# A change to a kernel

A Trainium2 kernel in raw Bass. Each change is traced through the code before it is run; then its result is given, and at the end why.

## The inputs

From the reference program:

~~~python
D_MODEL = 1024
BATCH = 1
SEQ = 256
DEPTH = 2
BLOCK = 128
A_WIDTH = D_MODEL // 2
A_HEAD_DIM = 64
A_HEADS = A_WIDTH // A_HEAD_DIM
A_KV_HEADS = A_HEADS // 4
WINDOW = 128
B_WIDTH = D_MODEL - A_WIDTH
SSM_GROUP = 16
SSM_GROUPS = B_WIDTH // SSM_GROUP
SSM_STATE = 64
DT_MIN = 0.001
DT_MAX = 0.1
C_WIDTH = D_MODEL
C_HEADS = A_HEADS
C_HEAD_DIM = C_WIDTH // C_HEADS
C_KV_HEADS = C_HEADS // 4
IDX_HEADS = 8
IDX_DIM = 64
TOPK_MAX = 256
NUM_BUCKETS = 32
REL_MAX_DIST = 1024
EPS = 1e-6
NEG_INF = -1e30
EVEN_SPLITS = (A_WIDTH, A_KV_HEADS * A_HEAD_DIM, A_KV_HEADS * A_HEAD_DIM, A_WIDTH, B_WIDTH, B_WIDTH)
ODD_SPLITS = (C_WIDTH, C_KV_HEADS * C_HEAD_DIM, C_KV_HEADS * C_HEAD_DIM, C_WIDTH,
              IDX_HEADS * IDX_DIM, IDX_DIM, IDX_HEADS)
N_EVEN = (DEPTH + 1) // 2
N_ODD = DEPTH // 2
GRID_W = 64
CTX_LEN = 256
N_MIXERS = 2
N_ATTN_LAYERS = (DEPTH + 1) // 2
N_SSM_LAYERS = DEPTH // 2
HEAD_DIM = 64
N_HEADS = D_MODEL // HEAD_DIM
N_KV_HEADS = N_HEADS // 4
def setup_inputs(seed=0):
    out = dict(first_inputs(seed))
    for name, value in second_inputs(seed + 1).items():
        if name != "x":
            out[name + "_2"] = value
    return out
def setup_inputs(seed=0):
    import zlib
    import numpy as np
    out = dict(_drawn_inputs(seed))
    spreads = {}
    factors = {'norm_g': 2.772,
     'ev_q_norm_g': 8.0,
     'ev_k_norm_g': 8.0,
     'ev_sinks': 4.818,
     'ev_ssm_log_dt': 3.976,
     'ev_ssm_a_re': 200.0,
     'ev_ssm_a_im': 4.087,
     'ev_ssm_b_re': 5.222,
     'ev_ssm_b_im': 5.128,
     'ev_ssm_c_re': 5.246,
     'ev_ssm_c_im': 5.494,
     'ev_glu_b': 8.0,
     'od_q_norm_g': 8.0,
     'od_k_norm_g': 8.0,
     'ada_b_2': 3.453,
     'norm_mix_g_2': 2.819,
     'norm_ffn_g_2': 2.704,
     'attn_sinks_2': 64.0,
     'ssm_conv_b_2': 64.0,
     'ssm_D_2': 120.782,
     'ssm_norm_g_2': 23.52}
    for name, (base, spread) in spreads.items():
        noise = np.random.default_rng([zlib.crc32(name.encode()), seed]).standard_normal(out[name].shape)
        drawn = base * np.exp(spread * noise) if base else spread * noise
        out[name] = __import__('jax').numpy.asarray(drawn.astype(out[name].dtype))
    for name, factor in factors.items():
        out[name] = (out[name] * factor).astype(out[name].dtype)
    return out
~~~

## The kernel

This version passes the check below. Parts that the changes do not touch are left out, as marked.

~~~python
import math
from contextlib import ExitStack
import numpy as np
import concourse.bass as bass
from concourse import mybir
F32 = mybir.dt.float32
BF16 = mybir.dt.bfloat16
F32R = mybir.dt.float32r
ACT = mybir.ActivationFunctionType
ALU = mybir.AluOpType
AX_X = mybir.AxisListType.X
P = 128
D = 1024
KT = D // P
L = 256
QT = L // P
# ... lines 17 to 22 left out
OD_HEADS = 8
# ... lines 24 to 26 left out
FT = FF // P
FH = FT // 2
# ... lines 29 to 32 left out
RING = 4
AUX = 3
AT_SCALE = 64 ** -0.5
ROUND = 1.5 * 2.0 ** 23
TWO_PI = 2.0 * math.pi
PI2_A = 6.28125
PI2_B = round((TWO_PI - PI2_A) * 2 ** 20) / 2 ** 20
# ... lines 40 to 54 stand in the diff
AT_PAIRS = AT_HEADS // 2
STEPS = 4
SSM_WHOLE = 3
# ... lines 58 to 63 left out
LIN_TILES = [
    ("ev_in", 18), ("glu", 8), ("ev_out", 8), ("od_ki", 1), ("od_in", 24), ("od_out", 8),
    ("qkv", 12), ("rope_late", 2), ("attn", 3 * AT_HEADS + AT_HEADS // 2), ("w_o", 8), ("ffn0a_in", 2 * FH), ("ffn0a_out", 8), ("ffn0b_in", 2 * FH),
    ("ffn0b_out", 8), ("ssm_dt", 1), ("ssm_in", 48),
    ("ssm_heads", M_HEADS + DT_), ("ssm_out", 8), ("ffn1a_in", 2 * FH), ("ffn1a_out", 8), ("ffn1b_in", 2 * FH), ("ffn1b_out", 8),
]
# ... lines 70 to 76 stand in the diff
    ("xc_tok2", 2), ("states1", 2), ("xc_tok3", 2), ("states2", 2), ("x_tok0", 2), ("states3", 2), ("x_tok1", 2),
    ("added0", 2), ("x_tok2", 2), ("added1", 2), ("x_tok3", 2), ("added2", 2), ("added3", 2),
    ("ssm_heads", M_HEADS + GROUPS), ("y_sums0", 1), ("over_y0", 2), ("y_sums1", 1), ("over_y1", 2), ("norm5", 2), ("norm6", 2),
# ... lines 80 to 95 left out
    def mark(self, ins):
        ins.then_inc(self.sem, 1)
        self.n = self.n + 1
# ... lines 99 to 135 left out
def program(nc, t):
    with ExitStack() as ctx:
# ... lines 138 to 140 left out
        def sig(name):
            if name not in sems:
                sems[name] = ctx.enter_context(nc.semaphore(name))
            return sems[name]
        blocks_of, b = {}, 0
        for name, n, _ in STREAM:
            blocks_of.setdefault(name, []).extend(range(b, b + n))
            b += n
        block_of = {name: blocks[0] for name, blocks in blocks_of.items()}
        lin_of = bases(LIN_TILES)
        aux_of = bases(AUX_TILES)
# ... lines 152 to 156 left out
        ones = sb("ones", [P, P])
# ... lines 158 to 171 left out
        arena, hn = places(("arena", [P, ARENA], F32), ("hn", [P, KT, 2 * L], F32))
        W_UNITS = 4
        hid_split, w_split, hn_hi, _, hn_lo = places(
# ... lines 175 to 177 left out
        _, od_hi, w_split_od = places(
            ("od_start", [P, 20480], F32), ("od_hi", [P, KT, L], F32R), ("w_split_od", [P, W_UNITS, 2, KT * P], F32R))
        od_lo = hn_lo[:, :, L:2 * L]
        _, q1_lo, _, q1_hi = places(
            ("q1_start", [P, 4096], F32), ("q1_lo", [P, KT, L], F32R), ("q1_between", [P, 1024], F32),
            ("q1_hi", [P, KT, L], F32R))
        _, rows_split, heads_split = places(
            ("rows_start", [P, 27648], F32), ("rows_split", [P, 2, L], F32R), ("heads_split", [P, 2 * M_HEADS], F32R))
        _, ssm_places = places(("ssm_start", [P, 18432], F32), ("w_split_ssm", [P, 2, 2, KT * P], F32R))
        _, ssm_place = places(("place_start", [P, 28352], F32), ("w_split_ssm_late", [P, 2, KT * P], F32R))
        w_split_ssm = (ssm_places[:, 0], ssm_places[:, 1], ssm_place)
        w_split_dt, = places(("w_split_dt", [P, 2, KT * 2 * M_HEADS], F32R))
        y_hi, out_b, out_c, _, y_lo, out_a = places(
# ... lines 191 to 194 left out
        lin = ctx.enter_context(nc.psum_tensor("lin", [P, RING, 2 * L], F32))
        aux = ctx.enter_context(nc.psum_tensor("aux", [P, AUX, 2 * L], F32))
# ... lines 197 to 215 left out
        end = mem.at
# ... lines 217 to 253 left out
        small = sb("small", [P, 12, 8])
# ... lines 255 to 261 left out
        q1 = mem.take(OD_HEADS, L)
        k1 = mem.take(2, L)
        v1 = mem.take(2, L)
        gate1 = mem.take(OD_HEADS, L)
# ... lines 266 to 268 left out
        wi = mem.take(QT, OD_HEADS)
        v_tok1 = mem.take(QT, 2 * P)
# ... lines 271 to 274 left out
        lh0 = mem.take(OD_HEADS, P)
        lh1 = mem.take(OD_HEADS, L)
        at = mem.at
        sq1 = mem.take(10, L)
        end = mem.at
        mem.at = at
        pt1 = mem.take(OD_HEADS, 3 * P)
# ... lines 282 to 314 left out
        end = mem.at
# ... lines 316 to 356 left out
        def full(eng, banks, tile, later=0):
            eng.wait_ge(sig(banks + "_full"), later + (lin_count(tile) if banks == "lin" else tile + 1))
        def frees(ins, banks, tile):
            sems_, n = (lin_free, RING) if banks == "lin" else (aux_free, AUX)
            ins.then_inc(sems_[tile % n], 1)
        def taken(eng, banks, tile, turns=0):
            sems_, n = (lin_free, RING) if banks == "lin" else (aux_free, AUX)
            eng.wait_ge(sems_[tile % n], turns + (tile // n + 1))
# ... lines 365 to 371 left out
            return aux[:, tile % AUX, :] if banks == "aux" else lin[:, tile % RING, :]
# ... lines 373 to 393 left out
        for name, n, _ in STREAM:
            first = seen.get(name, 0)
            seen[name] = first + n
            count = len(blocks_of[name])
            for m in range(first, first + n):
# ... lines 399 to 404 left out
                else:
                    stage = {"od_small": "od_ki"}.get(name, name)
                    tiles = dict(LIN_TILES)[stage] // count
                    used.append(("lin_full", lin_count(lin_of[stage] + tiles * (m + 1) - 1)))
# ... lines 409 to 428 left out
        def _(sp):
# ... lines 430 to 432 left out
            for name, n, cols in STREAM:
                first, skip = b0, loaded.get(name, 0)
                b0, loaded[name] = b0 + n, skip + n
                def load(i, k):
# ... lines 437 to 450 left out
                    if b == RING + 2 and name == "ev_in":
                        for dst, const in ((pair[:], "pair"), (qk_g[:], "qk_g"), (sink[:], "sink"), (sc_c[:], "cc"),
# ... lines 453 to 455 left out
                            sp.dma_start(dst, t[const]).then_inc(sig("const_in"), 16)
# ... lines 457 to 495 left out
        def weights_hi(act, name, u):
            parts, w, b = unit(name, u)
            act.wait_ge(w_in[b % RING], 16 * (b // RING + 1))
            before = lin_of[name] + u - chain(name)[2]
            if name == "od_in" and u < W_UNITS:
                before = lin_of["ev_out"] + KT - W_UNITS + u
            if before >= lin_of["ssm_in" if name[:3] == "ssm" else chain(name)[0]]:
                full(act, "lin", before)
            act.activation(parts[:, 0], w, ACT.Copy).then_inc(sig("w_high"), 1)
# ... lines 505 to 516 left out
        def out_weights_hi(act, n):
# ... lines 518 to 524 left out
            act.activation(parts[:, 0], w, ACT.Copy).then_inc(sig("out_high"), 1)
# ... lines 526 to 530 left out
        def _(pool):
# ... lines 532 to 534 left out
            nc.gpsimd.memset(ones[:], 1.0).then_inc(sig("made"), 1)
# ... lines 536 to 546 left out
            pool.wait_ge(sig("w_low"), unit_of["od_in"] + 2)
# ... lines 548 to 553 left out
            for dst, name in ((rope_cs, "rope_cs"), (rope_perm, "rope_perm"), (mask2, "mask2")):
                pool.dma_start(dst, t[name]).then_inc(sig("at_in"), 16)
# ... lines 556 to 559 left out
            for dst, name in ((conv_w, "conv_w"), (ssm_mask, "ssm_mask")):
                pool.dma_start(dst, t[name]).then_inc(sig("ssm_in"), 16)
# ... lines 562 to 565 left out
                taken(pool, "lin", y_tile(n))
# ... lines 567 to 570 left out
        def ada_copies(act, first, n):
            for m in range(first, first + n):
                act.wait_ge(sig("ada_used"), 4 * m + 4)
                if m:
                    act.wait_ge(sig("ada_summed"), m)
                act.activation(ada_sb[:], modp[:, 0:L], ACT.Copy).then_inc(sig("ada_copied"), 1)
        def act_norm(act, k, width, after=None, shift=None, meanwhile=None, before=None, later=None, last=None,
# ... lines 578 to 580 left out
            for kt in range(KT):
# ... lines 582 to 587 left out
                act.activation(hn[:, kt, 0:width], xres[:, kt, 0:width], ACT.Square).then_inc(sig("squares"), 1)
# ... lines 589 to 593 left out
            full(act, "aux", tile)
            n = width // P
            frees(act.activation(rcol[:, 0:n], aux[:, tile % AUX, 0:n], ACT.Sqrt, scale=1.0 / D, bias=eps[:]), "aux",
                  tile)
# ... lines 598 to 612 left out
        def softmax_exps(act, own, layer, logits, stats, sinks):
            for qt in range(QT):
                act.wait_ge(sig(f"maxima{layer}"), qt + 1)
                for h in range(8):
                    ins = act.activation(logits[qt][:, h, :], logits[qt][:, h, :], ACT.Exp,
                                         bias=stats[:, 2 + qt, h:h + 1], accum_out=stats[:, 6 + qt, h:h + 1])
                if sinks:
                    own.mark(ins)
                    ins = act.activation(stats[:, 8 + qt, :], stats[:, 4 + qt, :], ACT.Exp)
                ins.then_inc(sig(f"exps{layer}"), 1)
        head_roots = small[:].rearrange("p a b -> p (a b)")[:, 0:32]
        def roots(act, name, n, scale):
            tile = aux_of[name]
            full(act, "aux", tile)
            frees(act.activation(head_roots[:, 0:n], aux[:, tile % AUX, 0:n], ACT.Sqrt, scale=scale, bias=eps[:]),
                  "aux", tile)
# ... lines 629 to 634 left out
                full(dve, "aux", tile)
# ... lines 636 to 639 left out
                    frees(ins, "aux", tile)
        def copies(act, name, n, src, dst):
            for m in range(n):
                tile = aux_of[name] + m
                full(act, "aux", tile)
                frees(act.activation(dst(m), src(aux[:, tile % AUX]), ACT.Copy), "aux", tile)
# ... lines 646 to 657 left out
                    full(act, "lin", tile)
# ... lines 659 to 661 left out
                          "lin", tile)
                    nth += 1
        def second_block_scalar(act, own):
# ... lines 665 to 688 left out
                    full(act, "lin", tile)
                    frees(act.activation(turned_slot(i, s, n), lin[:, tile % RING, :], ACT.Copy), "lin", tile)
# ... lines 691 to 695 left out
                full(act, "lin", tile)
                frees(act.activation(dst, lin[:, tile % RING, :], ACT.Copy), "lin", tile)
# ... lines 698 to 704 left out
                full(act, "lin", tile)
                frees(act.activation(rope_late[:, n], lin[:, tile % RING, :].rearrange("p (a b) -> p a b", a=2), ACT.Copy),
                      "lin", tile)
# ... lines 708 to 719 left out
            full(act, "lin", turned_tile(AT_PAIRS - 1, 1, 2))
# ... lines 721 to 742 left out
                    taken(act, "lin", tile)
# ... lines 744 to 746 left out
                    full(act, "lin", tile)
                    frees(act.activation(zs[:, n - 32, :], lin[:, tile % RING, 0:L], ACT.Silu), "lin", tile)
# ... lines 749 to 775 left out
            def square_y(n):
                act.wait_ge(sig("y_gated"), n + 1)
                act.activation(y_sq[:, n], ys[:, n], ACT.Square).then_inc(sig("y_squares"), 1)
# ... lines 779 to 784 left out
                    full(act, "aux", cb_tile(g))
                    frees(act.activation(cb[:, g % 2], aux[:, cb_tile(g) % AUX, 0:L], ACT.Copy), "aux", cb_tile(g))
                tile = rows_tile(h)
                full(act, "aux", tile)
                if p >= 3:
                    full(act, "lin", y_tile(p - 3))
# ... lines 791 to 795 left out
                frees(ins, "aux", tile)
# ... lines 797 to 803 left out
                full(act, "aux", tile)
                frees(act.activation(y_roots[half_], aux[:, tile % AUX, 0:L], ACT.Sqrt, scale=1.0 / L, bias=eps[:]), "aux", tile)
# ... lines 806 to 809 left out
            def y_high(kts):
                for kt in kts:
                    y_ready(act, kt)
                    act.activation(y_hi[:, kt], ys[:, kt], ACT.Copy).then_inc(sig("y_high"), 1)
# ... lines 814 to 841 left out
            taken(dve, "aux", tile)
            dve.reciprocal(rcol[:, 0:width // P], rcol[:, 0:width // P]).then_inc(sig("rms"), 1)
            full(dve, "aux", tile + 1)
# ... lines 845 to 865 left out
            frees(dve.tensor_copy(rcol[:, 0:1], rcol[:, 0:1]), "aux", tile + 1)
        def maxima(dve, own, layer, qt, logits, stats, sinks):
# ... lines 868 to 876 left out
            ins.then_inc(sig(f"maxima{layer}"), 1)
        def probabilities(dve, own, layer, logits, stats, sinks):
            for qt, width in ((0, P), (1, L)):
                dve.wait_ge(sig(f"exps{layer}"), qt + 1)
# ... lines 881 to 884 left out
                dve.tensor_tensor(logits[qt], logits[qt], each(share, width), ALU.mult)\
                    .then_inc(sig(f"probs{layer}"), 1)
# ... lines 887 to 889 left out
                full(dve, "aux", tile)
# ... lines 891 to 898 left out
                    in1=add, op0=ALU.mult, op1=ALU.add), "aux", tile)
                if n in (1, 5):
                    for m in range(2 if n == 1 else 3):
                        taken(dve, "aux", tile - m)
                    maxima(dve, own, layer, n // 4, logits, stats, sinks)
        def gated_tile(dve, tile, n, layer, chunk, parts):
            full(dve, "lin", tile)
# ... lines 906 to 910 left out
            frees(ins, "lin", tile)
# ... lines 912 to 916 left out
        def modulated(dve, own, k, width, layer, chunk, nth, first=None, second=None):
# ... lines 918 to 933 left out
                    full(dve, "lin", tile)
                    taken(dve, "lin", tile - 1)
                    product = silu_g[:, nth % 2, 0:width]
                    frees(dve.tensor_tensor(product, lin[:, tile % RING, 0:width], product, ALU.mult), "lin", tile)
# ... lines 938 to 946 left out
            full(dve, "lin", tile)
# ... lines 948 to 959 left out
                                           in1=dst[:, :, 0:L - 1], op0=ALU.mult, op1=ALU.add), "lin", tile)
        def modulations(dve, own, first, n):
            dve.wait_ge(sig("ada_summed"), first + n)
# ... lines 963 to 968 left out
        def second_block_vector(dve, own):
# ... lines 970 to 974 left out
            def pair_maxima(i, j):
# ... lines 976 to 988 left out
                if j > 0:
                    own.link(ins)
                    tiles = slice(0, 2) if j == 1 else slice(2, 4)
                    ins = tt(stat2[:, 3, heads, tiles], stat2[:, 1, heads, tiles], each(nsink2[:, 0, heads], 2), ALU.add)
                ins.then_inc(sig("maxima2"), 1)
            def shares(i, late):
                heads, tiles = slice(2 * i, 2 * i + 2), slice(2 * late, 2 * late + 2)
# ... lines 996 to 1013 left out
                full(dve, "lin", tile)
                own.link(dve.tensor_copy(hn_hi[:, i, :], lin[:, tile % RING, :]))
                frees(tt(out_lo[:, i, :], lin[:, tile % RING, :], hn_hi[:, i, :].bitcast(F32), ALU.subtract), "lin", tile)
# ... lines 1017 to 1090 left out
            full(dve, "lin", tile)
            frees(ts(dt2, lin[0:64, tile % RING, :], dt_cols[:, 0:1], None, ALU.add), "lin", tile)
            taken(dve, "lin", tile)
# ... lines 1094 to 1171 left out
                    full(dve, "aux", tile)
# ... lines 1173 to 1176 left out
                    frees(ins, "aux", tile)
# ... lines 1178 to 1194 left out
                    full(dve, "aux", tile)
# ... lines 1196 to 1198 left out
                    frees(ins, "aux", tile)
# ... lines 1200 to 1207 left out
                full(dve, "lin", tile)
                frees(stt(out=ys[:, n], in0=ys[:, n], scalar=ssm_cols[:, 0, n:n + 1], in1=lin[:, tile % RING, 0:L],
                          op0=ALU.mult, op1=ALU.add), "lin", tile)
# ... lines 1211 to 1217 left out
                    full(dve, "lin", tile)
                    frees(tt(from_start[p % 3][:, h % 2], lin[:, tile % RING, :].rearrange("p (a b) -> p a b", a=2),
                             twice(cm[:, h // 4, :]), ALU.mult), "lin", tile)
                for h in pair:
                    taken(dve, "aux", rows_tile(h))
# ... lines 1223 to 1225 left out
                taken(dve, "aux", cb_tile(p // 2))
# ... lines 1227 to 1234 left out
                    full(dve, "aux", tile)
# ... lines 1236 to 1238 left out
                        frees(ins, "aux", tile)
# ... lines 1240 to 1268 left out
        def _(act):
            own = Count(act, sig("act_own"))
            for dst, name in ((relb, "relb"), (hot, "hot")):
                act.dma_start(dst, t[name]).then_inc(sig("rel_in"), 16)
# ... lines 1273 to 1285 left out
            act.activation(par[:, 3, :], par[:, 0, :], ACT.Exp).then_inc(sig("s5_dt"), 1)
# ... lines 1287 to 1296 left out
                    tile = lin_of["ev_in"] + n
                    full(act, "lin", tile)
                    frees(act.activation(into[n], lin[:, tile % RING, 0:L], ACT.Silu if n >= 10 else ACT.Copy),
                          "lin", tile)
# ... lines 1301 to 1309 left out
            act.activation(sq0[:, 1:5, :], qa, ACT.Square).then_inc(sig("squares_qk0"), 1)
# ... lines 1311 to 1317 left out
            act.activation(roots_wide.rearrange("p (a b) -> p a b", a=20), each(head_roots[:, 0:20], P // 2), ACT.Copy)\
                .then_inc(sig("roots_wide"), 1)
            act.wait_ge(sig("const_in"), 176)
            act.activation(sc_c[:], sc_c[:], ACT.Silu).then_inc(sig("silu_c"), 1)
# ... lines 1322 to 1327 stand in the diff
            for h in range(2):
                tile = aux_of["s5_y"] + h
                full(act, "aux", tile)
# ... lines 1331 to 1337 left out
                frees(act.activation(late, late, ACT.Gelu_apprx_tanh), "aux", tile)
            copies(act, "probs0", EV_HEADS, lambda ps: ps[:, 0:3 * P], lambda h: pt[:, h, :])
            ev_tiles(14, 18)
            def cat_high(n):
# ... lines 1342 to 1345 left out
                act.activation(od_hi[:, n, :], cat[:, n, :], ACT.Copy).then_inc(sig("cat_high"), 1)
# ... lines 1347 to 1351 left out
                tile = lin_of["glu"] + 2 * n + 1
                full(act, "lin", tile)
                frees(act.activation(qa[:, n], lin[:, tile % RING, 0:L], ACT.Sigmoid, bias=glu_b[:, 4 + n:5 + n]),
                      "lin", tile)
# ... lines 1356 to 1362 left out
            def ev_weights(kt):
                if kt < W_UNITS:
                    weights_hi(act, "ev_out", kt + W_UNITS)
                if kt in (5, 6):
                    weights_hi(act, "od_in", kt - 5)
            act_norm(act, 1, L, "ev_out", before=ev_weights)
            for kt in range(KT):
                act.wait_ge(sig("hn_ready"), KT + kt + 1)
                act.activation(od_hi[:, kt, :], hn[:, kt, 0:L], ACT.Copy).then_inc(sig("od_high"), 1)
# ... lines 1372 to 1377 stand in the diff
                tile = lin_of["od_ki"] + n
                if 1 <= n <= 24 - W_UNITS:
                    weights_hi(act, "od_in", n - 1 + W_UNITS)
                full(act, "lin", tile)
                if n == 0:
                    act.activation(ki[0:64], lin[0:64, tile % RING, 0:L], ACT.Copy)
# ... lines 1384 to 1416 stand in the diff
        def _(dve):
            own = Count(dve, sig("dve_own"))
# ... lines 1419 to 1530 left out
            for h in range(2):
                tiles = slice(8 * h, 8 * h + 8)
# ... lines 1533 to 1547 left out
            for h in range(2):
                tiles = slice(8 * h, 8 * h + 8)
# ... lines 1550 to 1567 left out
                full(dve, "aux", tile)
# ... lines 1569 to 1575 left out
                full(dve, "aux", tile)
                frees(tt(cat[:, n, :], aux[:, tile % AUX, 0:L], gate_a[:, n, :], ALU.mult), "aux", tile)
            def cat_low(n):
                dve.wait_ge(sig("cat_high"), n + 1)
                tt(od_lo[:, n, :], cat[:, n, :], od_hi[:, n, :].bitcast(F32), ALU.subtract).then_inc(sig("cat_low"), 1)
            for n in range(4):
                tile = lin_of["glu"] + 2 * n
                full(dve, "lin", tile)
                taken(dve, "lin", tile + 1)
                frees(stt(out=qa[:, n], in0=lin[:, tile % RING, 0:L], scalar=glu_b[:, n:n + 1], in1=qa[:, n],
                          op0=ALU.add, op1=ALU.mult), "lin", tile)
                taken(dve, "lin", tile)
# ... lines 1588 to 1596 left out
                    full(dve, "lin", tile)
                    frees(tt(xres[:, n, 0:L], lin[:, tile % RING, 0:L], xres[:, n, 0:L], ALU.add), "lin", tile)
                    taken(dve, "lin", tile)
            def ev_weights_low(n):
                if n == 0:
                    dve.wait_ge(sig("w_low"), unit_of["ev_out"] + W_UNITS)
# ... lines 1603 to 1607 left out
            def od_low(kt):
                dve.wait_ge(sig("od_high"), kt + 1)
                tt(od_lo[:, kt, :], hn[:, kt, 0:L], od_hi[:, kt, :].bitcast(F32), ALU.subtract).then_inc(sig("od_low"), 1)
# ... lines 1611 to 1618 left out
            for m in range(6):
                taken(dve, "aux", aux_of["index"] + m)
                qt, heads, width = index_heads(m)
# ... lines 1622 to 1645 left out
            probabilities(dve, own, 1, (lh0, lh1), small, False)
            def q1_low(n):
                dve.wait_ge(sig("q1_high"), n + 1)
                tt(q1_lo[:, n, :], q1[:, n, :], q1_hi[:, n, :].bitcast(F32), ALU.subtract).then_inc(sig("q1_low"), 1)
            for n in range(8):
# ... lines 1651 to 1658 stand in the diff
                if n == 2:
                    dve.wait_ge(sig("w_low"), unit_of["od_out"] + 5)
                for name, u in {2: (("od_out", 5),), 3: (("od_out", 6),), 4: (("od_out", 7),), 5: (("qkv", 0), ("qkv", 1)),
# ... lines 1662 to 1666 left out
        def _(pe):
            mm = nc.tensor.matmul
            def begin(banks, tile):
                sems_, n = (lin_free, RING) if banks == "lin" else (aux_free, AUX)
                if isinstance(tile, int) and tile < n:
                    return
                pe.wait_ge(sems_[tile % n], tile // n)
            def fills(ins, banks):
                ins.then_inc(sig(banks + "_full"), 1)
# ... lines 1676 to 1691 left out
            def split_together(units, x, width, norm):
                for name, u, m in units:
                    begin("lin", lin_of[name] + u)
                for kt in range(KT):
                    x_hi, x_lo = x(kt)
                    pe.wait_ge(sig("rounded"), KT * (norm - 2) + kt + 1)
                    for name, u, m in units:
                        if kt == 0:
                            pe.wait_ge(sig("w_low"), unit_of[name] + u + 1)
                        parts, _, _ = unit(name, u)
# ... lines 1702 to 1706 left out
                    for name, u, m in units:
                        parts, _, _ = unit(name, u)
# ... lines 1709 to 1712 left out
            def split_unit(name, u, kts, x, width, m=P, waits=None):
                parts, _, _ = unit(name, u)
                tile = lin_of[name] + u
                begin("lin", tile)
                pe.wait_ge(sig("w_low"), unit_of[name] + u + 1)
                for kt in range(kts):
                    if waits is not None:
                        pe.wait_ge(sig(waits[0]), waits[1] + kt + 1)
                    hi, lo = (parts[:, part, kt * m:(kt + 1) * m] for part in range(2))
                    x_hi, x_lo = x(kt)
                    mm(lin[0:m, tile % RING, 0:width], hi, x_hi, start=kt == 0, stop=False)
                    mm(lin[0:m, tile % RING, 0:width], hi, x_lo, start=False, stop=False)
                    ins = mm(lin[0:m, tile % RING, 0:width], lo, x_hi, start=False, stop=kt == kts - 1)
                fills(ins, "lin")
            def two_units(name, kts, x, width, waits):
# ... lines 1728 to 1730 left out
                for kt in range(kts):
                    pe.wait_ge(sig(waits[0]), waits[1] + kt + 1)
                    x_hi, x_lo = x(kt)
                    for u in range(2):
                        parts, _, _ = unit(name, u)
# ... lines 1736 to 1742 left out
            def split_linear(name, kts, x, width, waits=None, later=None, norm=None, two=False):
                first = 0
                if two:
                    first = 2
                    two_units(name, kts, x, width, waits)
                if norm is not None:
                    first = 3
                    split_together([(name, u, P) for u in range(first)], x, width, norm)
                for u in range(first, dict(SPLIT)[name]):
                    split_unit(name, u, kts, x, width, waits=waits if u == 0 else None)
# ... lines 1753 to 1755 left out
            def ada_groups(n):
                pe.wait_ge(sig("ada_copied"), n + 1)
                for j in range(2):
                    at = L + 16 * n + 8 * j
                    ins = mm(modp[:, at:at + 8], ada_sb[:, j * P:(j + 1) * P], group_pick[:], start=True, stop=True)
                ins.then_inc(sig("ada_summed"), 1)
            def ada(blocks):
                for n in range(ada_at[0], ada_at[0] + blocks):
                    b = blocks_of["ada"][n]
                    if n == 0:
                        pe.wait_ge(sig("silu_c"), 1)
                    if n in (24, 32, 44):
                        pe.wait_ge(sig("mod_read"), {24: 1, 32: 3, 44: 4}[n])
                    pe.wait_ge(w_in[b % RING], 16 * (b // RING + 1))
                    for part in range(2):
                        kt = n % 4 * 2 + part
                        for q in range(4):
                            at = (4 * part + q) * L
                            ins = mm(modp[32 * q:32 * q + 32, 0:L], sc_c[:, kt, :], ring[:, b % RING, at:at + L],
                                     start=kt == 0, stop=kt == KT - 1)
                    ins.then_inc(sig("ada_used"), 1)
                ada_at[0] += blocks
            def head_sums(name, groups, parts, src):
                tile = aux_of[name]
                begin("aux", tile)
                select = pair[:, 0:P:P // 2] if parts == 2 else ones[:, 0:1]
                for n, terms in enumerate(groups):
                    for qt in range(QT):
                        at = (n * QT + qt) * parts
                        for kt in terms:
# ... lines 1786 to 1794 stand in the diff
                    for qt in range(QT):
                        at = (n % 2 * QT + qt) * P
                        col = (n * QT + qt) * parts
                        by = roots_wide[:, col * (P // 2):(col + 2) * (P // 2)] if parts == 2 else \
                            head_roots[:, col:col + 1].to_broadcast([P, P])
                        ins = nc.tensor.transpose(aux[:, tile % AUX, at:at + P], by, ident[:])
                    if n % 2 or n == groups - 1:
                        fills(ins, "aux")
# ... lines 1803 to 1821 left out
            begin("aux", aux_of["bias"])
            fills(mm(aux[0:EV_HEADS, aux_of["bias"] % AUX, 0:3 * P], relb, hot, start=True, stop=True), "aux")
            pe.wait_ge(sig("made"), 1)
# ... lines 1825 to 1831 stand in the diff
                begin("lin", tile)
                for kt in range(KT):
                    if m == 0:
# ... lines 1835 to 1839 left out
            def ev_in(first, end):
# ... lines 1841 to 1881 left out
                fills(ins, "aux")
            ev_unit(12)
# ... lines 1884 to 1889 stand in the diff
                for qt in range(QT):
                    for n in range(n_src):
                        at = (qt * n_src + n) * P
                        ins = nc.tensor.transpose(aux[:, tile % AUX, at:at + P], src(n)[:, qt * P:(qt + 1) * P],
                                                  ident[:])
                fills(ins, "aux")
            pe.wait_ge(sig("c_ready"), 1)
            pe.wait_ge(sig("kd_in"), 16)
            for n in range(4):
# ... lines 1899 to 1901 left out
                for m in range(4):
                    j = 4 * n + m
                    for part in range(2):
                        for power in range(STEPS):
                            late = STEPS - 1 - power
                            ins = mm(aux[32 * power:32 * power + 32, tile % AUX, m * P + 32 * late:(m + 1) * P],
# ... lines 1908 to 1915 stand in the diff
                        (1, range(2 * (n - 2), 2 * (n - 2) + 2), L)
                    for m, h in enumerate(heads):
                        ins = mm(aux[:, tile % AUX, m * width:(m + 1) * width], q(h, qt), k(h)[:, 0:width],
                                 start=True, stop=True)
                    fills(ins, "aux")
            def transposed_probs(layer, logits, heads):
                pe.wait_ge(sig(f"probs{layer}"), 2)
                for h in heads:
                    tile = aux_of[f"probs{layer}"] + h
                    begin("aux", tile)
                    for n, src in enumerate((logits[0][:, h, :], logits[1][:, h, 0:P], logits[1][:, h, P:L])):
                        ins = nc.tensor.transpose(aux[:, tile % AUX, n * P:(n + 1) * P], src, ident[:])
                    fills(ins, "aux")
# ... lines 1929 to 1939 stand in the diff
            s5_out(1)
            ev_unit(16)
# ... lines 1942 to 1957 left out
            split_linear("ev_out", KT, lambda kt: (od_hi[:, kt, :], od_lo[:, kt, :]), L, waits=("cat_low", 0))
            ada(2)
            norm(1, L, between=lambda: ada(1))
            def first_od_units():
                b = block_of["od_small"]
                pe.wait_ge(w_in[b % RING], 16 * (b // RING + 1))
                pe.wait_ge(sig("w_low"), unit_of["od_in"] + 2)
# ... lines 1965 to 1967 left out
                for kt in range(KT):
                    end = {"start": kt == 0, "stop": kt == KT - 1}
# ... lines 1970 to 1975 left out
                    for u in range(2):
                        parts, _, _ = unit("od_in", u)
# ... lines 1978 to 1981 left out
                    for u in range(2):
                        parts, _, _ = unit("od_in", u)
# ... lines 1984 to 1988 left out
            def wi_tokens():
                tile = aux_of["wi"]
                begin("aux", tile)
                taken(pe, "lin", lin_of["od_ki"])
                for qt in range(QT):
# ... lines 1994 to 2003 stand in the diff
                    taken(pe, "lin", lin_of["od_in"] + 3)
                qt, heads, width = index_heads(m)
                for q, h in enumerate(heads):
                    ins = mm(aux[:, tile % AUX, q * width:(q + 1) * width],
# ... lines 2008 to 2044 stand in the diff
                taken(pe, "aux", aux_of["probs1"] + h)
                cols = slice((h // 4) * P, (h // 4 + 1) * P)
                mm(aux[:, tile % AUX, 0:L], v_tok1[:, 0, cols], pt1[:, h, 0:L], start=True, stop=False)
                ins = mm(aux[:, tile % AUX, P:L], v_tok1[:, 1, cols], pt1[:, h, L:3 * P], start=False, stop=True)
                fills(ins, "aux")
            split_linear("od_out", KT, lambda kt: (q1_hi[:, kt, :], q1_lo[:, kt, :]), L, waits=("q1_low", 0))
# ... lines 2051 to 2154 left out
            def w_o_part(u, kts):
# ... lines 2156 to 2158 left out
                parts, _, _ = unit("w_o", u)
# ... lines 2160 to 2290 left out
            for i in range(DT_ + 2):
# ... lines 2292 to 2322 left out
                if i >= 2:
# ... lines 2324 to 2329 left out
                    for step in range(6):
                        qt, d = step // 3, step % 3 - 1
                        cols = slice(qt * P, (qt + 1) * P)
                        for e in range(2):
                            h = 2 * n + e
                            heads = slice(h % 4 * 64, h % 4 * 64 + 64)
# ... lines 2336 to 2472 left out
~~~

## The check

Each version is built for the chip and then run in the instruction-level simulator with its race detector on. The run must end, and the outputs must be finite and agree with the reference within bounds. A version can fail by a data race, a semaphore race, a deadlock, NaN or inf, wrong values, a read of memory that it has not written, or a refusal by the build. The simulator fills memory that was never written with NaN and refuses most reads of bytes that still belong to an earlier tile. The race detector takes semaphore waits and drains, with what follows from them, as order. Queue order serves between TensorE's matmuls and transposes, except in the row-tile case below; on another engine it does not order a compute instruction's write after an earlier compute instruction's read, whatever the distance. It also counts as data races, when nothing orders them, two engines on one PSUM bank and 32-partition quadrant, reads included; two matmuls from different row tiles of one tiling mode into one bank and quadrant; and two Pool instructions in which different Q7 cores both read or both write the same 16 partitions, the cores being counted from each operand's start partition. A wait on an engine's compute instruction covers its earlier compute instructions. Most reads of SBUF or PSUM bytes last written under another tensor's name are refused, padding included.

## Change 1, to the kernel above

~~~diff
--- before.py
+++ after.py
@@ -40,15 +40,18 @@
 PI2_C = TWO_PI - PI2_A - PI2_B
 SMALL = 64 + OD_HEADS
 STREAM = [
-    ("ev_in", 9, 2 * KT * P), ("glu", 2, 4 * 4 * P), ("ev_out", 4, 2 * KT * P), ("od_in", 1, 2 * KT * P),
-    ("ada", 3, 2 * KT * P), ("od_small", 1, KT * SMALL), ("od_in", 1, 2 * KT * P), ("ada", 1, 2 * KT * P),
-    ("od_in", 10, 2 * KT * P), ("ada", 20, 2 * KT * P), ("od_out", 4, 2 * KT * P),
+    ("ev_in", 7, 2 * KT * P), ("ada", 4, 2 * KT * P), ("ev_in", 2, 2 * KT * P), ("glu", 2, 4 * 4 * P),
+    ("ev_out", 4, 2 * KT * P), ("od_in", 1, 2 * KT * P), ("ada", 3, 2 * KT * P), ("od_small", 1, KT * SMALL),
+    ("od_in", 2, 2 * KT * P), ("ada", 1, 2 * KT * P),
+    *[(name, n, 2 * KT * P) for _ in range(6) for name, n in (("od_in", 1), ("ada", 2))],
+    *[(name, 1, 2 * KT * P) for _ in range(3) for name in ("od_in", "ada")], ("ada", 1, 2 * KT * P),
+    ("od_out", 4, 2 * KT * P),
     ("qkv", 2, 2 * KT * P), ("ada", 4, 2 * KT * P), ("qkv", 4, 2 * KT * P), ("w_o", 4, 2 * KT * P),
-    ("ffn0a_in", 2, 2 * KT * P), ("ada", 4, 2 * KT * P), ("ffn0a_in", FH - 2, 2 * KT * P),
+    ("ada", 2, 2 * KT * P), ("ffn0a_in", 2, 2 * KT * P), ("ada", 2, 2 * KT * P), ("ffn0a_in", FH - 2, 2 * KT * P),
     ("ffn0a_out", KT, FH * P), ("ffn0b_in", FH, 2 * KT * P), ("ffn0b_out", KT, FH * P),
     ("ssm_dt", 1, KT * 2 * M_HEADS), ("ssm_in", 1, 2 * KT * P), ("ada", 2, 2 * KT * P), ("ssm_in", 23, 2 * KT * P),
     ("ada", 10, 2 * KT * P), ("ssm_out", 8, DT_ * P),
-    ("ffn1a_in", 2, 2 * KT * P), ("ada", 4, 2 * KT * P), ("ffn1a_in", FH - 2, 2 * KT * P),
+    ("ada", 2, 2 * KT * P), ("ffn1a_in", 2, 2 * KT * P), ("ada", 2, 2 * KT * P), ("ffn1a_in", FH - 2, 2 * KT * P),
     ("ffn1a_out", KT, FH * P), ("ffn1b_in", FH, 2 * KT * P), ("ffn1b_out", KT, FH * P),
 ]
 SLOT = 2 * KT * P
@@ -70,7 +73,7 @@
 AUX_TILES = [
     ("bias", 1), ("norm0", 2), ("s5_bt", 8), ("qk_norm0", 1), ("s5_bu", 4), ("s5_k", 4), ("over_qk_norm0", 3), ("v_tok0", 1),
     ("scores0", 6), ("s5_y", 2), ("probs0", 8), ("out0", 4),
-    ("norm1", 2), ("wi", 1), ("index", 6), ("kq_norm1", 1), ("over_kq_norm1", 5), ("v_tok1", 1), ("scores1", 6), ("probs1", 8),
+    ("norm1", 2), ("wi", 1), ("index", 6), ("v_tok1", 1), ("kq_norm1", 1), ("over_kq_norm1", 5), ("scores1", 6), ("probs1", 8),
     ("out1", 8),
     ("norm2", 2), ("rope_k", 1), ("v_tok2", 2), ("rope", 2), ("norm3", 2),
     ("norm4", 2), ("ssm_rows", 1), ("bc_tok", 4), ("bx_tok", 4), ("xc_tok0", 2), ("xc_tok1", 2), ("states0", 2),
@@ -1322,6 +1325,7 @@
             copies(act, "s5_k", 4, lambda ps: ps.rearrange("p (a b) -> p a b", a=2),
                    lambda n: kmat[:, 2 * n:2 * n + 2, :])
             copies(act, "v_tok0", 1, lambda ps: ps[:, 0:L], lambda n: v_tok.rearrange("p a b -> p (a b)"))
+            ada_copies(act, 0, 1)
             ev_tiles(10, 12)
             softmax_exps(act, own, 0, (lg0, lg1), small, True)
             ev_tiles(12, 14)
@@ -1372,6 +1376,18 @@
                 if kt == 5:
                     weights_hi(act, "od_in", 2)
             weights_hi(act, "od_in", 3)
+            def row_exps(qt):
+                act.wait_ge(sig("maxima1"), qt + 1)
+                logits = (lh0, lh1)[qt]
+                for h in range(OD_HEADS):
+                    ins = act.activation(logits[:, h, :], logits[:, h, :], ACT.Exp, bias=small[:, 2 + qt, h:h + 1],
+                                         accum_out=small[:, 6 + qt, h:h + 1])
+                ins.then_inc(sig("exps1"), 1)
+            def turned_probs(heads):
+                for h in heads:
+                    tile = aux_of["probs1"] + h
+                    full(act, "aux", tile)
+                    frees(act.activation(pt1[:, h, :], aux[:, tile % AUX, 0:3 * P], ACT.Copy), "aux", tile)
             into = [ki] + [qi[:, n] for n in range(4)] + [k1[:, n] for n in range(2)] + \
                 [v1[:, n] for n in range(2)] + [q1[:, n] for n in range(8)] + [gate1[:, n] for n in range(8)]
             for n, dst in enumerate(into):
@@ -1384,33 +1400,39 @@
                     act.activation(ki[64:P], lin[0:64, tile % RING, 0:L], ACT.Copy)
                     frees(act.activation(wi_rows, lin[64:SMALL, tile % RING, 0:L], ACT.Copy), "lin", tile)
                 else:
-                    frees(act.activation(dst, lin[:, tile % RING, 0:L], ACT.Silu if n >= 17 else ACT.Copy), "lin", tile)
-                if n == 4:
-                    ada_copies(act, 0, 1)
-                if n >= 6 and n % 2 == 0 and (n - 6) // 2 < 6:
-                    m = (n - 6) // 2
+                    frees(act.activation(dst, lin[:, tile % RING, 0:L], ACT.Silu if n >= 23 else ACT.Copy), "lin", tile)
+                if n == 17:
+                    roots(act, "kq_norm1", 20, 1.0 / P)
+                if n == 20:
+                    row_exps(0)
+                if n == 21:
+                    row_exps(1)
+                if n == 22:
+                    act.activation(gate1[:, 0:6], gate1[:, 0:6], ACT.Silu)
+                    turned_probs(range(3))
+                    weights_hi(act, "od_out", 0)
+                if n == 23:
+                    weights_hi(act, "od_out", 1)
+                if 5 <= n < 11:
+                    m = n - 5
                     tile = aux_of["index"] + m
                     full(act, "aux", tile)
                     if m >= 2:
                         act.wait_ge(sig("rel_used"), m - 1)
                     frees(act.activation(rel[:, m % 2], aux[:, tile % AUX], ACT.Relu, scale=64 ** -0.5), "aux", tile)
-            taken(act, "lin", lin_of["od_in"] + 23)
-            own.mark(act.activation(sq1[:, 0:2, :], k1, ACT.Square))
-            act.activation(sq1[:, 2:10, :], q1, ACT.Square).then_inc(sig("squares_qk1"), 1)
-            ada_copies(act, 1, 1)
-            roots(act, "kq_norm1", 20, 1.0 / P)
-            copies(act, "v_tok1", 1, lambda ps: ps, lambda n: v_tok1.rearrange("p a b -> p (a b)"))
-            ada_copies(act, 2, 2)
-            softmax_exps(act, own, 1, (lh0, lh1), small, False)
-            ada_copies(act, 4, 1)
-            copies(act, "probs1", OD_HEADS, lambda ps: ps[:, 0:3 * P], lambda h: pt1[:, h, :])
-            ada_copies(act, 5, 1)
-            weights_hi(act, "od_out", 0)
-            weights_hi(act, "od_out", 1)
+                if n in (5, 6) or 9 <= n < 17:
+                    m = n - 5 if n < 9 else n - 7
+                    taken(act, "lin", lin_of["od_ki"] + n)
+                    act.activation(sq1[:, m, :], dst, ACT.Square).then_inc(sig("squares_qk1"), 1)
+                if n == 10:
+                    copies(act, "v_tok1", 1, lambda ps: ps, lambda n: v_tok1.rearrange("p a b -> p (a b)"))
+                if n in (4, 8, 12, 16, 23):
+                    ada_copies(act, {4: 1, 8: 2, 12: 3, 16: 4, 23: 5}[n], 1)
+            turned_probs(range(3, OD_HEADS))
             for n in range(OD_HEADS):
                 taken(act, "aux", aux_of["out1"] + n)
                 act.activation(q1_hi[:, n, :], q1[:, n, :], ACT.Copy).then_inc(sig("q1_high"), 1)
-                if n % 4 == 3:
+                if n in (1, 5):
                     weights_hi(act, "od_out", 2 + n // 4)
             second_block_scalar(act, own)
         @block.vector
@@ -1651,8 +1673,9 @@
                 tile = aux_of["out1"] + n
                 full(dve, "aux", tile)
                 frees(tt(q1[:, n, :], aux[:, tile % AUX, 0:L], gate1[:, n, :], ALU.mult), "aux", tile)
-                if n:
-                    q1_low(n - 1)
+                if n > 1:
+                    q1_low(n - 2)
+            q1_low(KT - 2)
             q1_low(KT - 1)
             modulations(dve, own, 0, 6)
             def query_weights(n):
@@ -1786,9 +1809,9 @@
                             ins = mm(aux[:, tile % AUX, at:at + parts], src(kt)[:, qt * P:(qt + 1) * P], select,
                                      start=kt == terms[0], stop=kt == terms[-1])
                 fills(ins, "aux")
-            def head_rows(name, groups, parts):
+            def head_rows(name, groups, parts, first=0, end=None):
                 pe.wait_ge(sig("roots_wide" if parts == 2 else name), 1)
-                for n in range(groups):
+                for n in range(first, groups if end is None else end):
                     tile = aux_of["over_" + name] + n // 2
                     if n % 2 == 0:
                         begin("aux", tile)
@@ -1825,7 +1848,7 @@
             norm(0, L)
             def ev_unit(m):
                 n, j = divmod(m, 2)
-                b = block_of["ev_in"] + n
+                b = blocks_of["ev_in"][n]
                 if j == 0:
                     pe.wait_ge(w_in[b % RING], 16 * (b // RING + 1))
                 tile = lin_of["ev_in"] + m
@@ -1884,6 +1907,7 @@
             s5_in(0)
             ev_unit(13)
             s5_in(1)
+            ada(2)
             def tokens(name, src, n_src):
                 tile = aux_of[name]
                 begin("aux", tile)
@@ -1908,8 +1932,8 @@
                                      b_pow[:, part, j, 0, :], c_pow[:, part, j, 0:power + 1, :],
                                      start=False, stop=m == 3 and part == 1)
                 fills(ins, "aux")
-            def scores(layer, q, k):
-                for n in range(6):
+            def scores(layer, q, k, tiles=range(6)):
+                for n in tiles:
                     tile = aux_of[f"scores{layer}"] + n
                     begin("aux", tile)
                     qt, heads, width = (0, range(4 * n, 4 * n + 4), P) if n < 2 else \
@@ -1929,11 +1953,14 @@
             half = lambda ap, s: ap[64 * s:64 * s + 64]
             head_rows("qk_norm0", 5, 2)
             tokens("v_tok0", lambda n: va, 1)
+            ada(2)
             for n in range(3):
                 taken(pe, "aux", aux_of["over_qk_norm0"] + n)
             scores(0, lambda h, qt: half(qa[:, h % 4, qt * P:(qt + 1) * P], h // 4), lambda h: half(ka, h // 4))
             for m in (14, 15):
                 ev_unit(m)
+                if m == 14:
+                    ada_groups(0)
             for n in range(AUX):
                 taken(pe, "aux", aux_of["s5_k"] + 3 - n)
             s5_out(0)
@@ -1994,10 +2021,7 @@
                     ins = nc.tensor.transpose(aux[:, tile % AUX, 8 * qt:8 * qt + 8], wi_rows[:, qt * P:(qt + 1) * P],
                                               ident[64:SMALL, 64:SMALL])
                 fills(ins, "aux")
-            def index(n):
-                if not 2 <= n < 8:
-                    return
-                m = n - 2
+            def index(m):
                 tile = aux_of["index"] + m
                 begin("aux", tile)
                 if m == 0:
@@ -2008,37 +2032,48 @@
                              half(qi[:, h // 2, qt * P:(qt + 1) * P], h % 2), half(ki, h % 2)[:, 0:width],
                              start=True, stop=True)
                 fills(ins, "aux")
-            def between(n):
-                if n == 0:
+            def odd_sums(tiles):
+                tile = aux_of["kq_norm1"]
+                if tiles[0] == 0:
+                    begin("aux", tile)
+                for n in tiles:
+                    pe.wait_ge(sig("squares_qk1"), n + 1)
+                    for qt in range(QT):
+                        ins = mm(aux[:, tile % AUX, n * QT + qt:n * QT + qt + 1], sq1[:, n, qt * P:(qt + 1) * P],
+                                 ones[:, 0:1], start=True, stop=True)
+                if tiles[-1] == 9:
+                    fills(ins, "aux")
+            def odd_scores(tiles):
+                scores(1, lambda h, qt: q1[:, h, qt * P:(qt + 1) * P], lambda h: k1[:, h // 4, :], tiles)
+            for u_ in range(2, 24):
+                split_unit("od_in", u_, KT, lambda kt: (od_hi[:, kt, :], od_lo[:, kt, :]), L)
+                if u_ == 2:
                     wi_tokens()
-                index(n)
-            for n in range(12):
-                for m in (2 * n, 2 * n + 1) if n else ():
-                    split_unit("od_in", m, KT, lambda kt: (od_hi[:, kt, :], od_lo[:, kt, :]), L)
-                    if m == 3:
-                        ada(1)
-                    if m == 4:
-                        ada_groups(0)
-                between(n)
-            ada(4)
-            ada_groups(1)
-            pe.wait_ge(sig("squares_qk1"), 1)
-            head_sums("kq_norm1", [[n] for n in range(10)], 1, lambda n: sq1[:, n, :])
-            ada(2)
-            head_rows("kq_norm1", 10, 1)
-            tokens("v_tok1", lambda n: v1[:, n], 2)
-            ada(2)
-            ada_groups(2)
-            for n in range(5):
-                taken(pe, "aux", aux_of["over_kq_norm1"] + n)
-            scores(1, lambda h, qt: q1[:, h, qt * P:(qt + 1) * P], lambda h: k1[:, h // 4, :])
-            ada(4)
-            ada_groups(3)
-            ada(4)
-            ada_groups(4)
-            transposed_probs(1, (lh0, lh1), range(8))
-            ada(4)
-            ada_groups(5)
+                if u_ in (4, 8, 12, 16, 23):
+                    ada_groups({4: 1, 8: 2, 12: 3, 16: 4, 23: 5}[u_])
+                if 4 <= u_ < 10:
+                    index(u_ - 4)
+                if u_ == 9:
+                    tokens("v_tok1", lambda n: v1[:, n], 2)
+                if u_ == 10:
+                    odd_sums(range(4))
+                if 11 <= u_ < 17:
+                    odd_sums((u_ - 7,))
+                if u_ == 17:
+                    head_rows("kq_norm1", 10, 1, 0, 6)
+                if 3 <= u_ < 16 or u_ == 17 or 20 <= u_ < 23:
+                    ada(1)
+                if u_ == 17:
+                    head_rows("kq_norm1", 10, 1, 6, 10)
+                if u_ == 18:
+                    for n in range(5):
+                        taken(pe, "aux", aux_of["over_kq_norm1"] + n)
+                    odd_scores(range(3))
+                if u_ == 19:
+                    odd_scores(range(3, 6))
+                if u_ == 22:
+                    transposed_probs(1, (lh0, lh1), range(3))
+            transposed_probs(1, (lh0, lh1), range(3, OD_HEADS))
             for h in range(OD_HEADS):
                 tile = aux_of["out1"] + h
                 begin("aux", tile)
~~~

### Trace

1. Hunks in order.
- STREAM: `ada` blocks move among `ev_in` and `od_in`. This touches ring slots and `w_in`.
- AUX_TILES: `v_tok1` moves before `kq_norm1`. The aux bank rotation modulo 3 shifts.
- ScalarE, `ada_copies(act, 0, 1)`: now follows `v_tok0`.
- ScalarE, new `row_exps` and `turned_probs`: touch `lh0`/`lh1`, `small`, `pt1`, `exps1`, aux frees.
- ScalarE od loop: Silu only from n >= 23, a wide in-place Silu of `gate1[:, 0:6]` at n == 22, squares per tile, index copies at n = 5..10, ada copies at 4, 8, 12, 16, 23.
- VectorE: `q1_low` lags by two.
- TensorE: `head_rows` and `scores` take ranges, `ev_unit` uses `blocks_of`, ada calls move, and the od loop runs u_ = 2..23 with attention work inside.

2. Stream against use of `ada`. Counts in the stream up to `od_out`: 4 + 3 + 1 + 12 + 3 + 1 = 24. On TensorE: `ada(2)`, `ada(2)`, `ada(2)`, `ada(1)` give 7 if the `between` runs once. The od loop adds u_ = 3..15 (13), u_ = 17 (1) and u_ = 20..22 (3), total 24. `od_in` blocks: 1 + 2 + 6 + 3 = 12, which is 24 units. `ev_in` is 7 + 2 = 9, and `blocks_of["ev_in"][n]` follows the gap. The counts agree.

3. Could the ring of 4 lock? `od_in` block 4 (units 8, 9) reuses the slot of ada block 7, used at u_ = 3. ScalarE wants it at n = 5, before freeing unit 4, so TensorE has already been able to pass u_ = 3. Middle: `od_in` block 8 (unit 16) reuses ada block 15, used at u_ = 11, and is wanted at n = 13. Late: block 9 (unit 18) reuses ada block 17, used at u_ = 13, and is wanted at n = 15, whose own unit is 14. Block 10 reuses ada 18, used at u_ = 14, wanted at n = 17. `od_out` block 0 reuses ada 21, used at u_ = 20, wanted at n = 22. Each use comes earlier on TensorE than what ScalarE still holds back.

4. Ada copies against `ada_used`. `ada_copies(act, m, 1)` waits for 4m + 4. At n = 4, 8 is needed, and after u_ = 3 the count is 8. At n = 8, 12 is needed, reached after u_ = 7. At n = 12, 16 comes after u_ = 11. At n = 16, 20 comes after u_ = 15. At n = 23, 24 comes after u_ = 22. `ada_groups(k)` stands at u_ = 4, 8, 12, 16, 23 and precedes that trip's `ada(1)`. Hence block 4k starts overwriting `modp[:, 0:L]` only after `ada_copied` is k, so ScalarE's read is finished. Group 0 stands before block 4 likewise. No hang and no bank conflict is seen here.

5. Squares. The list `into` is ki, qi 1..4, k1 5..6, v1 7..8, q1 9..16, gate1 17..24. Squares run at n = 5, 6 (m = 0, 1) and n = 9..16 (m = 2..9). Before each stands `taken(act, "lin", lin_of["od_ki"] + n)`, which waits for ScalarE's own freeing increment, so the read of `dst` follows the copy's completion. `odd_sums(range(4))` at u_ = 10 needs four squares, the last at n = 10 (unit 9). At u_ = 16, tile 9 needs n = 16 (unit 15). `kq_norm1` is filled at u_ = 16, and `roots` waits on it at n = 17. Satisfied.

6. Index and aux rotation. `index(u_ - 4)` for u_ = 4..9 matches ScalarE's m = n - 5 for n = 5..10. The tokens at u_ = 9 come after index 5, the copy is at n == 10, and the table order `index`, `v_tok1`, `kq_norm1`, `over_kq_norm1` agrees with both. v1 is complete at n = 8. Before the u_ = 9 transposes, `begin("lin", ...)` for unit 9 requires tile n = 6 only. Aux tile `v_tok1` begins on the free of index m = 3, which ScalarE gives at n = 8 after its copy of v1[1]. That wait therefore covers both v1 copies.

7. Softmax positions. `odd_scores` at u_ = 18 and 19 feed VectorE. `row_exps(0)` at n = 20 and `row_exps(1)` at n = 21 need units 19 and 20 at most, both behind the scores on TensorE. `transposed_probs` for heads 0..2 comes at u_ = 22, and ScalarE waits for it at n = 22, having freed n = 18..22, so unit 22's bank is free. `pt1` shares the place of `sq1`; `sq1` was last read by the sums at u_ = 16, before the fills seen here. The VectorE lines between are left out.

8. The wide Silu. The passing code applied Silu straight from PSUM for n >= 17. Now n = 17..22 does:
`frees(act.activation(dst, lin[:, tile % RING, 0:L], ACT.Silu if n >= 23 else ACT.Copy), "lin", tile)`
and at n == 22 the very next instruction is
`act.activation(gate1[:, 0:6], gate1[:, 0:6], ACT.Silu)`.
At n = 22, dst is `gate1[:, 5]`. The question is what orders the Silu's read of `gate1[:, 5]` after that copy's write. The copy increments `lin_free[...]`, but no `taken(act, "lin", ...)` stands before the Silu. The squares' `taken` runs only for n in 5, 6, 9..16. `weights_hi` runs for n <= 20. The `n == 17`, `20` and `21` branches do not fire. `turned_probs` and its `full` come after the Silu. So no wait lies between writer and reader.

9. Is some earlier wait sufficient? `full(act, "lin", tile)` at n = 22 came before the copy itself, so it cannot cover it. Through TensorE's `begin` it covers ScalarE up to the free of n = 18 alone. Thus at least `gate1[:, 5]` is read, and then rewritten, without order. ScalarE is strict FIFO in start, but the Trainium skill's VectorE page says a same-engine read after write needs a semaphore, and measured stale reads, a ScalarE accumulator output used as the next op's scale among them. The check takes waits and drains as order; queue order serves only between TensorE instructions. The overlap is plain: 256 fp32 columns per partition, same tensor.

10. Remaining places. VectorE reads `gate1` after out1 tiles, which follow `taken(pe, "aux", probs1 + h)`, ScalarE's later increments; ordered. `q1_low` covers 0..5 in the loop, then `KT - 2` and `KT - 1`: complete. `weights_hi(od_out, 2 + n // 4)` at n = 1, 5 gives units 2, 3 as before.

11. Weighing: ring order, ada counts and aux order hold on the printed lines, with omitted VectorE lines the residue. The unordered write and read of `gate1[:, 5]` on ScalarE holds on every schedule. The forecast is that the race detector reports it.

Verdict before the run: it fails with a data race (chance of passing: 7 in 100).

### Result

The version failed with a data race.

~~~text
RaceCondition: Single-core race (core 0)
READ(arena) without proper synchronization with prior op WRITE(arena) which is Activation instruction #226, but this READ is only synchronized with Activation instructions through #224.
Prior Instruction I-1380 : ACT Activation wait:S[lin_full]>=54 out=[dt.float32@arena_set+7680:[[31488, 128], [1, 256]]] in=[dt.float32@lin_set+512:[[2048, 128], [1, 256]], 0, 1, 0] func=ActivationFunctionType.Copy  update:S[lin_free1]++1
Current Instruction I-1408 : ACT Activation out=[dt.float32@arena_set+7168:[[31488, 128], [1, 1536]]] in=[dt.float32@arena_set+7168:[[31488, 128], [1, 1536]], 0, 1, 0] func=ActivationFunctionType.Silu 
~~~

## Trying a fix

Steps 8 and 9 found this read. The Silu reads all 1536 columns from arena 7168; the named Copy, Activation #226, wrote 7680, which is `gate1[:, 2]` at n = 19. Order reaches only #224, matching the free of n = 18. One `taken` on n = 22 covers every copy.

~~~diff
--- before.py
+++ after.py
@@ -1409,4 +1409,5 @@
                     row_exps(1)
                 if n == 22:
+                    taken(act, "lin", lin_of["od_ki"] + n)
                     act.activation(gate1[:, 0:6], gate1[:, 0:6], ACT.Silu)
                     turned_probs(range(3))
~~~

At n = 22 the lin tile is 34 + 22 = 56, so the new wait asks `lin_free[0]` for 15, which the copy just issued supplies; it cannot hang. Being ScalarE's own completion, it also covers n = 17 to 21. No memory or count changes. The risk is a second fault hidden behind this one, in the left-out VectorE lines or the early `transposed_probs`; the printed waits there hold, so passing is likelier than not. Chance of passing: 80 in 100.

The patched version passed the check.

The pass confirms that one wait on the free of n = 22 orders the wide Silu after all six copies, and that no second fault was hidden for the check; the patched version was not run on a chip. The patch cures the fault and keeps the whole change. It gives up only the start of the Silu before the last copy ends, an overlap that the dependence forbids. The printed lines show no other place to mend.

## Why change 1 failed

The deciding rule comes from the check: waits and drains give order, and ScalarE queue order does not. Before the change no such wait was needed, because each gate tile took its Silu straight from PSUM in one activation and ScalarE never read `gate1` back.

On a chip the harm is open. The skill pages measure stale same-engine reads on VectorE and for a ScalarE accumulator output, not for this form. The nearest write, `gate1[:, 5]`, is read only after 1280 earlier columns.

The trace in hindsight. The forecast was right, by the real cause. Steps 8 and 9 decided it: step 8 found no wait between the copy of n = 22 and the wide Silu, and step 9 put coverage at n = 18. Step 9 named "at least `gate1[:, 5]`"; the reported pair is another member of the same uncovered set, n = 19 to 22. Step 4 is false in one clause: `ada_groups` does not precede an `ada(1)` of the same trip at u_ = 16 and 23, since those trips run none. The group at u_ = 16 still stands before the `ada(1)` of u_ = 17, so the step's conclusion stands. The patched version passed, which settles for the check what steps 7 and 11 left to omitted lines.

To carry over. When an instruction on a compute engine other than TensorE reads what earlier instructions of the same engine wrote, as a wide in-place activation does, list every writer of its input and find a wait that covers it. A wait on the completion of the last writer covers the earlier ones. A `lin` ring wait through TensorE covers only copies at least RING tiles back, unless TensorE has passed another wait that covers a later one.
